# A change to a kernel

A Trainium2 kernel in Tile. Each change is traced through the code before it is run; then its result is given, and at the end why.

## The inputs

From the reference program:

~~~python
D_MODEL = 1024
BATCH = 1
SEQ = 512
DEPTH = 4
DEC_BATCH = 1
DEC_SEQ = 64
PAST_LEN = 128
CHUNK = 64
N_MIXERS = 3
N_RG = (DEPTH + 2) // 3
N_SWA = (DEPTH + 1) // 3
N_FOX = DEPTH // 3
D_FF = 4 * D_MODEL
HEAD_DIM = 64
N_HEADS = D_MODEL // HEAD_DIM
SWA_KV_HEADS = 4
SWA_GROUP = N_HEADS // SWA_KV_HEADS
WINDOW = 128
WIN_CHUNKS = WINDOW // CHUNK
FOX_Q_BLOCK = 128
LRU_WIDTH = D_MODEL
LRU_BLOCKS = 4
LRU_BLOCK_W = LRU_WIDTH // LRU_BLOCKS
CONV_WIDTH = 4
LRU_C = 8.0
N_BUCKETS = 32
MAX_DISTANCE = 128
ALPHA = (2.0 * DEPTH) ** 0.25
BETA = (8.0 * DEPTH) ** -0.25
LN_EPS = 1e-5
ATTN_SCALE = HEAD_DIM ** -0.5
kernel_name = "hybrid_streaming_encoder_step"
~~~

The reference program's inputs, by name, type and shape:

~~~text
x_prompt: float32 [1, 512, 1024]
x_sample: float32 [1, 64, 1024]
state_rg_conv: float32 [2, 1, 3, 1024]
state_rg_h: float32 [2, 1, 1024]
cache_swa_k: float32 [1, 1, 128, 4, 64]
cache_swa_v: float32 [1, 1, 128, 4, 64]
cache_fox_k: float32 [1, 1, 128, 16, 64]
cache_fox_v: float32 [1, 1, 128, 16, 64]
cache_fox_logf: float32 [1, 1, 128, 16]
ln_gain: float32 [4, 2, 1024]
ln_bias: float32 [4, 2, 1024]
ffn_w_up: float32 [4, 1024, 4096]
ffn_w_down: float32 [4, 4096, 1024]
rg_w_in: float32 [2, 1024, 2048]
rg_conv_w: float32 [2, 4, 1024]
rg_conv_b: float32 [2, 1024]
rg_gate_w: float32 [2, 4, 256, 512]
rg_gate_b: float32 [2, 4, 512]
rg_lambda: float32 [2, 1024]
rg_w_out: float32 [2, 1024, 1024]
swa_w_qkv: float32 [1, 1024, 1536]
swa_sinks: float32 [1, 16]
swa_w_out: float32 [1, 1024, 1024]
rel_bias_table: float32 [32, 16]
fox_w_in: float32 [1, 1024, 3088]
fox_b_f: float32 [1, 16]
fox_w_out: float32 [1, 1024, 1024]
~~~

## The kernel

This version passes the check below. Parts that the changes do not touch are left out, as marked.

~~~python
from contextlib import ExitStack
# ... lines 2 to 8 stand in the diff
ALU = mybir.AluOpType
PSUM = bass.MemoryType.PSUM
DRAM = bass.MemoryType.DRAM
P = 128
C = 8
TP = 512
TS = 64
T = TP + TS
NH = T // 2
RT = 580
SO = 515
SLOT = 584
# ... lines 21 to 26 left out
FREE = (AF.Copy, AF.Identity, AF.Square, AF.Relu)
# ... lines 28 to 30 left out
_n = 0
for _name, _w in (("lng", 64), ("lnb", 64), ("cw", 64), ("cb", 16), ("gbr", 16), ("gbi", 16),
                  ("lam", 16), ("h0", 16), ("cst", 48), ("sink", 24), ("bf", 16)):
    _cols[_name] = _n
    _n += _w
NPAR = _n
# ... lines 37 to 58 left out
SIDX = {n: i for i, n in enumerate(SLICES)}
class Load:
    RATE = {"vector": (1.4, 105), "scalar": (1.02, 110), "gpsimd": (2.5, 120)}
    LAT = 150.0
    def __init__(self):
        self.now = 0.0
        self.t = {n: 0.0 for n in self.RATE}
        self.dma = [0.0, 0.0, 0.0]
        self.written, self.used = {}, {}
        self.func = None
    def cost(self, name, n):
        a, b = self.RATE[name]
        return a * n + b
    def pick(self, n, *names):
        return min(names, key=lambda e: max(self.t[e], self.now) + self.cost(e, n))
    def region(self, x):
        s, ap = x.offset, x.ap
        if x.space != DRAM:
            s, ap = s % ap[0][0], ap[1:]
        runs = [(s, s + 1)]
        for d, n in reversed(ap):
            lo, hi = runs[0][0], runs[-1][1]
            if d == 0 or n == 1:
                continue
            if len(runs) == 1 and d <= hi - lo or n * len(runs) > 16:
                runs = [(lo, hi + d * (n - 1))]
            else:
                runs = [(p + d * i, q + d * i) for i in range(n) for p, q in runs]
        return x.tensor.name, runs
    def ready(self, *xs, by=None):
        t = 0.0
        for x in xs:
            k, runs = self.region(x)
            for lo, hi in runs:
                t = max([t] + [w + (e != by) * self.LAT for a, b, w, e in self.written.get(k, ()) if a < hi and lo < b])
        return t
    def account(self, outs, ins, t, e=None):
        for x in ins:
            k = x.tensor.name
            self.used[k] = max(self.used.get(k, 0.0), t)
        for x in outs:
            k, runs = self.region(x)
            w = self.written.get(k, [])
            for lo, hi in runs:
                w = [v for v in w if v[0] < lo or v[1] > hi]
            self.written[k] = w + [(lo, hi, t, e) for lo, hi in runs]
    def reuse(self, old, new):
# ... lines 106 to 121 stand in the diff
            else:
                c = load.cost(name, n) + (5.4 * n if op == "reciprocal" else 0.0) + 95.0 * (len(outs) - 1)
                if name == "scalar" and a[1] not in FREE and a[1] != load.func:
# ... lines 125 to 135 stand in the diff
        for x in out.shape:
            n *= x
        d[0] = max(d[0], load.ready(src, out)) + 60.0
# ... lines 139 to 151 stand in the diff
        self.at = self.out = None
class Net:
    def __init__(self, ctx, tc, a):
        self.tc, self.nc, self.a = tc, Core(tc.nc), a
# ... lines 156 to 163 stand in the diff
        self.tacc = 0.0
        self.pint, self.rot, self.nrot = PINT, ROT, 0
        self.ndma = self.nsplit = self.npe = 0
        self.pend, self.lows = [], []
        self.wst, self.wt, self.turns = {}, {}, {}
    def nm(self, n):
        self.uid += 1
        return f"{n}_{self.uid}"
    def slot(self, n, dt=F32, shape=None):
        return self.sb.tile(shape or [P, SLOT], dt, name=self.nm(n), tag="slot", bufs=self.nslot)
    def half(self, n, dt=F32):
        return self.sb.tile([P, NH + 4], dt, name=self.nm(n), tag="half", bufs=12)
    def tiny(self, n):
        return self.sb.tile([P, 8], F32, name=self.nm(n), tag="tiny", bufs=14)
    def psum(self, tag):
        old = self.turns.get(tag, [])[-2:]
        if len(old) == 2:
            for o in list(self.pend):
                if o.out is None and any(isinstance(x, bass.AP) and x.tensor.name == old[0].tensor.name for x in o.on):
                    self.force(o)
        return self.turn(self.ps.tile([P, 512], F32, name=self.nm(tag), tag=tag, bufs=2), tag, 2)
    def turn(self, t, tag, n):
        h = self.turns.setdefault(tag, [])
        self.load.reuse(h[-n] if len(h) >= n else None, t)
        h.append(t)
        return t
    def pmain(self):
        self.nrot += 1
        return self.psum(self.rot[self.nrot % len(self.rot)])
    paux = pmain
    def par(self, name, i=0, w=1):
# ... lines 195 to 201 stand in the diff
        t = self.turn(self.sb.tile([P, 1024], F32, name=self.nm("ws"), tag="ws", bufs=STG), "ws", STG)
        n = 1024 // parts
        for k in range(parts):
            self.nc.sync.dma_start(t[:, n * k:n * k + n], self.a["w"][self.todo[i]][:, n * k:n * k + n])
            if k < parts - 1:
                yield
        self.wst[i] = t
        self.ndma += 1
    def op(self, f, engines, n, on=(), due=0.0):
        o = Op(f, engines, n, on, due)
        self.pend.append(o)
        self.pend.sort(key=lambda o: o.due)
# ... lines 214 to 220 stand in the diff
                self.force(d)
        if o.out is None:
            self.emit(o)
    def since(self, o):
        if o.at is None:
            if any(isinstance(d, Op) and d.out is None for d in o.on):
                return None
            o.at = self.load.ready(*[x for d in o.on for x in (d.out if isinstance(d, Op) else (d,))])
        return o.at
    def react(self):
        ld = self.load
        while True:
            self.start_jobs()
            for o in self.pend:
                at = self.since(o)
                if at is None:
                    continue
                e = ld.pick(o.n, *o.engines)
                if ld.t[e] <= ld.now + self.horizon and at <= max(ld.t[e], ld.now) + self.slack:
                    self.emit(o)
# ... lines 241 to 245 left out
    def split_ops(self, i, k, f, on, due, engines=DP, read=None):
        e = {}
        def hi(eng):
# ... lines 249 to 251 left out
        def lo(eng):
            l = self.slot("wl", F32R)
            eng.tensor_tensor(l[:, :512], f(), e["h"][:, :512].bitcast(F32), op=ALU.subtract)
            self.wt.setdefault(i, {})[k] = (e["h"], l)
# ... lines 256 to 258 left out
        a = self.op(hi, ("scalar",), 512, on, due - 10)
        self.wops[i, k] = self.op(lo, engines, 512, [a], due)
# ... lines 261 to 266 left out
    def wsplit(self, i, k, engines=DP, due=0.0):
        self.readers.setdefault(i, 2)
        f = self.wst[i][:, 512 * k:512 * k + 512]
        self.split_ops(i, k, lambda: f, [f], due, engines, (i, 1))
    def wpair(self, i, k, due=0.0):
        self.readers.setdefault(i, 7)
        part = lambda n, q: self.wst[i + n][:, 512 * q:512 * q + 512]
        raw = self.sums.setdefault(i, {})
        def tt(n, x, y, op, due):
            on = [raw[v][0] if isinstance(v, int) else v for v in (x, y)]
            get = lambda v: raw[v][1]["t"][:, :512] if isinstance(v, int) else v
            e = {}
            def f(eng):
                e["t"] = self.slot("ss")
                eng.tensor_tensor(e["t"][:, :512], get(x), get(y), op=op)
                self.was_read(i, 2)
                return [e["t"][:, :512]]
            raw[n] = (self.op(f, self.DP, 512, on, due), e)
        if k == 5:
            tt(5, part(1, 0), part(1, 1), ALU.add, due - 30)
# ... lines 287 to 297 left out
    def plan(self):
        self.jobs, self.sums, i = [], {}, 0
        while i < len(self.todo):
            kind, l, m = SLICES[self.todo[i]]
# ... lines 302 to 307 left out
        self.jpos = {(i, k): n for n, (i, k, _) in enumerate(self.jobs)}
        self.njob = self.nused = 0
        self.wops, self.readers, self.dues = {}, {}, {}
    def load_more(self):
        while self.ndma < len(self.todo) and self.ndma < self.nsplit + STG:
            for _ in self.stage():
                pass
    def next_job(self):
        i, k, last = self.jobs[self.njob]
        assert last < self.ndma
        (self.wsplit if k < 2 and last == i else self.wpair)(i, k, due=self.due_of(self.njob))
        self.njob += 1
        return self.wops[i, k]
    def due_of(self, n):
        d = self.dues.get(self.jobs[n][:2])
        if d is None:
            d = self.npe + 24.0 * (n - self.nused)
        return d
    def start_jobs(self):
        self.load_more()
        while self.njob < len(self.jobs) and self.njob < self.nused + 2 * self.ring:
            i, k, last = self.jobs[self.njob]
            if last >= self.ndma or i >= self.cap:
                return
            self.next_job()
    def feed(self, upto=-1):
# ... lines 334 to 337 left out
        while True:
# ... lines 339 to 341 left out
            i, k, last = self.jobs[self.njob]
            if last >= self.ndma:
                assert self.njob > upto
                return
            if self.njob <= upto or i < self.cap and self.njob < self.nused + 2 * self.ring and (
                    self.njob < self.nused + 2 * self.near or self.njob < 24 or
                    n < 2 * self.burst and self.load.ready(self.wst[last]) <= self.load.now):
# ... lines 349 to 358 left out
    def piece(self, i, k):
        n = self.jpos[i, k]
        if self.reacting:
            while self.njob <= n:
                self.load_more()
                self.next_job()
            if self.wops[i, k].out is None:
                self.force(self.wops[i, k])
        elif k not in self.wt.get(i, ()):
            self.feed(n)
        return self.wt[i][k]
    def done(self, *names):
# ... lines 371 to 376 left out
    def task(self, g):
        self.bg.append(g)
    def later(self, f, *on):
        self.mid.append((self.load.ready(*on) + self.margin, f))
    margin = 100.0
    def pump(self, force=False):
        mid, self.mid = self.mid, []
        for t, f in mid:
            if force or t <= self.load.now:
                f()
            else:
                self.mid.append((t, f))
        for g in list(self.bg):
            try:
                next(g)
            except StopIteration:
                self.bg.remove(g)
    def drain(self, tasks=None):
        while any(g in self.bg for g in (tasks if tasks is not None else self.bg)):
            self.pump(True)
    def step(self, mms, n, evac, ps=None, start=True, stop=True, resume=False):
        nc = self.nc
        ps = self.pmain() if ps is None else ps
        last = len(mms) - 1
# ... lines 401 to 414 left out
    def wmm(self, w, js, rhs):
        out = []
        for j, (rh, rl) in zip(js, rhs):
            hi, lo = (x[j // 4][:, (j % 4) * P:(j % 4) * P + P] for x in w)
# ... lines 419 to 484 left out
    def ln_task(self, half, idx, final=False):
# ... lines 486 to 554 left out
    def res_evac(self, m, first, last, lnidx, final=False):
# ... lines 556 to 577 left out
    def out_evac(self, half, m, first, last, lnidx, ps, final=False):
# ... lines 579 to 584 left out
    def out_step(self, half, name, m, pairs, rhs, first, last, lnidx, final=False):
# ... lines 586 to 610 left out
    def ffn(self, i, final=False):
# ... lines 612 to 617 left out
        for b in range(4):
# ... lines 619 to 652 left out
                def f(half, ps):
                    x = {}
                    def u():
                        if "u" not in x:
                            x["u"] = self.half("u")[:, :NH]
                        return x["u"]
                    square(m, half, u, [ps[:, :NH]], lambda: ps[:, :NH])
                    if half == 1:
                        self.ndown += 1
                        if b == 0 and self.ndown % 2 == 0:
                            self.ring = self.ring_ffn - self.ndown // 2 * (self.ring_ffn - self.ring_str) / 4
# ... lines 664 to 667 left out
            def sums(m, half, x, y, op):
                e = {}
                def add(eng):
                    e["u"] = self.half("u")[:, :NH]
                    eng.tensor_tensor(e["u"], x[:, :NH], y.out[0], op=op)
                    return [e["u"]]
                square(m, half, lambda: e["u"], [self.op(add, ("vector",), NH, [x[:, :NH], y], -1.0)])
            def unit(g):
# ... lines 676 to 683 left out
                def run(p):
                    hi, lo = self.piece(i0, p)
                    mms = []
                    for j, (rh, rl) in enumerate(rhs_of[p]()):
                        wh, wl = (t[:, j * P:j * P + P] for t in (hi, lo))
                        mms += [(wh, rh), (wh, rl), (wl, rh)]
                    n = bank[p]
                    if p in (1, 2, 4, 5):
                        x[n] = self.pmain()
                    elif p == 6:
                        self.force(x[1])
                    elif p == 7:
                        self.force(x[6])
                    elif p == 3:
                        self.force(x[5])
                    def copy(eng):
                        v = self.half("v")[:, :NH]
                        eng.activation(v, x[n][:, :NH], AF.Copy)
                        return [v]
                    def evac(_):
                        if p in (1, 5, 4, 6):
                            x[p] = self.op(copy, ("scalar",), NH, [x[n][:, :NH]], -2.0)
                        elif p == 2:
                            sums(2 * g, 0, x["w"], x[1], ALU.add)
                        elif p == 7:
                            sums(2 * g + 1, 1, x["z"], x[5], ALU.add)
                            sums(2 * g + 1, 0, x["z"], x[4], ALU.subtract)
                        elif p == 3:
                            sums(2 * g, 1, x["y"], x[6], ALU.add)
                    self.step(mms, NH, evac, x[n], p in (1, 2, 4, 5), True, p in (3, 6, 7))
                    self.used(i0, p)
# ... lines 715 to 734 left out
            last = None
            for g in range(4):
                run = unit(g)
# ... lines 738 to 746 left out
                last = run
# ... lines 748 to 763 left out
            if b < 3:
                order = [(1, 0), (1, 1)] + [(h, m) for m in range(2, 8) for h in (0, 1)]
            else:
                order = [(0, m) for m in range(2, 8)] + [(1, m) for m in range(8)]
# ... lines 768 to 775 left out
    def ffn_order(self, i):
# ... lines 777 to 780 left out
        for b in range(4):
# ... lines 782 to 791 left out
            seq = [(0, 1), (0, 2), (0, 5), (0, 4), (0, 6)]
# ... lines 793 to 815 left out
    def split_out(self, name, rhs, lnidx, second):
        def run(half, kh, j):
            for mm in range(2):
                self.out_step(half, name(kh, j), 2 * j + mm, [(4 * mm + c, 4 * kh + c) for c in range(4)], rhs,
                              kh == 0, kh == 1, lnidx)
            if half == 1:
                self.done(name(kh, j))
# ... lines 823 to 836 left out
    def rglru(self, l, lnidx):
# ... lines 838 to 840 left out
        def conv(m):
# ... lines 842 to 850 left out
            h, lo = self.slot("ch", F32R), self.slot("cl", F32R)
# ... lines 852 to 862 left out
            def f(half, ps):
                if half == 0:
                    up[m] = self.slot("up")
                    nc.gpsimd.memset(up[m][:, 0:3], 0.0)
                    nc.gpsimd.tensor_copy(up[m][:, SO:SO + 3], self.par("cst", (l * 8 + m) * 3, 3))
                    nc.gpsimd.memset(up[m][:, SO + 3 + TS:SLOT], 0.0)
                    nc.scalar.activation(up[m][:, 3:3 + NH], ps[:, :NH], AF.Copy)
                else:
                    k = TP - NH
                    copy(up[m][:, 3 + NH:3 + TP], ps[:, :k], k)
                    copy(up[m][:, SO + 3:SO + 3 + TS], ps[:, k:NH], TS)
                    self.task(conv(m))
# ... lines 875 to 921 left out
            def f(half, ps):
                if half == 0:
                    G[m] = self.slot("G")
                copy(G[m][:, half * NH:(half + 1) * NH], ps[:, :NH], NH)
                if half == 1:
                    G2.add(m)
# ... lines 928 to 939 left out
        def late():
# ... lines 941 to 974 left out
        ps = []
# ... lines 976 to 1004 left out
    def setup(self, nslot, todo=None):
        nc = self.nc
        self.nslot = nslot
        self.todo = list(range(len(SLICES))) if todo is None else todo
# ... lines 1009 to 1021 left out
        self.acc = [None, None]
# ... lines 1023 to 1035 left out
        for _ in range(9):
# ... lines 1037 to 1040 left out
        for _ in first:
# ... lines 1042 to 1044 left out
        for _ in range(2):
# ... lines 1046 to 1093 left out
class Net2(Net):
# ... lines 1095 to 1104 left out
    def _att(self):
        self.vready = False
        while self.att_on or self.units or self.flight:
            new = self.units.pop(0) if self.units and self.vready else None
            old = self.flight
            at = lambda n: [u for age, u in old if age == n]
            if new:
                new["qk"]()
            for u in at(2):
                self.transp(u)
            for u in at(3):
                u["av"]()
            for u in at(1):
                u["sc"]()
            if new:
                new["mx"]()
            for u in at(2):
                self.tevac(u)
            for u in at(3):
# ... lines 1124 to 1129 left out
    def att_finish(self):
        self.att_on = False
        while self.units or self.flight:
# ... lines 1133 to 1135 left out
    def qk3x(self, items, start=True, stop=True):
        nc = self.nc
        for i, (a, b) in enumerate(((0, 0), (0, 1), (1, 0))):
            for out, q, k in items:
# ... lines 1140 to 1142 left out
        def f(half, ps):
            if half == 0:
                store[m] = (self.slot("qh", F32R), self.slot("ql", F32R))
            s = slice(half * NH, (half + 1) * NH)
            qh, ql = store[m]
            nc.scalar.activation(qh[:, s], ps[:, :NH], AF.Copy, scale=0.125)
            nc.vector.scalar_tensor_tensor(ql[:, s], ps[:, :NH], 0.125, qh[:, s].bitcast(F32), op0=ALU.mult,
                                           op1=ALU.subtract)
        return f
    def q_sample(self, q):
        nc = self.nc
        qs = self.sb.tile([P, 2, P], F32R, name=self.nm("qs"), tag="qs", bufs=2)
# ... lines 1155 to 1160 left out
    def split2(self, hi, lo, src, eng):
        nc = self.nc
        nc.scalar.activation(hi, src, AF.Copy)
        eng.tensor_tensor(lo, src, hi.bitcast(F32), op=ALU.subtract)
# ... lines 1165 to 1172 left out
    def wait_o(self, ps):
        for p in ps:
            while p not in self.O:
                self.pump(True)
    def transp(self, u):
        u["t"] = [self.psum("t") for _ in range(2)]
# ... lines 1179 to 1198 left out
    def bias_setup(self):
# ... lines 1200 to 1204 left out
        for _ in range(16):
            yield
        ps = self.paux()
# ... lines 1208 to 1216 left out
    def swa(self, lnidx):
# ... lines 1218 to 1222 left out
        kc = self.slot("kc", shape=[P, 2, P])
        nc.sync.dma_start(kc, self.a["skc"])
        kcs = self.slot("kcs", F32R, shape=[P, 2, 2, P])
        self.split2(kcs[:, 0], kcs[:, 1], kc, nc.vector)
        ko = self.slot("ko", shape=[P, 2, 256])
# ... lines 1228 to 1232 left out
            def f(half, ps):
                if half == 0:
                    Kt[g] = (self.slot("kh", F32R), self.slot("kl", F32R))
                s = slice(half * NH, (half + 1) * NH)
                kh, kl = Kt[g]
                nc.scalar.activation(kh[:, s], ps[:, :NH], AF.Copy)
                nc.vector.tensor_tensor(kl[:, s], ps[:, :NH], kh[:, s].bitcast(F32), op=ALU.subtract)
                if half == 1:
                    nc.scalar.activation(ko[:, g, 0:P], ps[:, 384 - NH:TP - NH], AF.Copy)
                    nc.scalar.activation(ko[:, g, P + 64:256], ps[:, TP - NH:NH], AF.Copy)
                    if g == 1:
                        nc.sync.dma_start(self.a["swk"], ko)
            return f
        def bias_load(p):
            bt = self.slot("bt", shape=[P, 2, 256])
# ... lines 1248 to 1256 left out
        def bias_band(p):
            bt = B[p][0]
            nc.gpsimd.tensor_tensor(bt, bt, band[:, :256].unsqueeze(1).to_broadcast([P, 2, 256]), op=ALU.add)
        def pair(p):
# ... lines 1261 to 1264 left out
            def unit(d):
                regions = [(0, 2, 128, 0, 256), (256, 3, 256, 0, 256)] if d else [(128, 0, 0, 128, 128), (256, 1, 0, 0, 256)]
                u = {"n": (512, 512)}
                ops = [(2 * h + i, h, r[0], r[4], r[3]) for h in range(2) for i, r in enumerate(regions)]
                if d == 0:
                    ops += [(4, 0, 0, P, None), (5, 1, 0, P, None)]
                n = len(ops)
                def qk():
# ... lines 1273 to 1276 left out
                    u["s"] = [self.psum("s") for _ in range(2)]
                    for col, b, k0, _, w in regions:
                        self.qk3x([(u["s"][h][:, col:col + w], [q[i][64 * h:64 * h + 64, P * b:P * b + P] for i in range(2)],
                                    [k[i][64 * h:64 * h + 64, k0:k0 + w] for i in range(2)]) for h in range(2)])
                    if d == 0:
                        qq = [x["qs"][:, i] for i in range(2)]
                        self.qk3x([(u["s"][0][:, 0:P], qq, [kcs[:, i, g] for i in range(2)])])
                        self.qk3x([(u["s"][1][:, 0:P], qq, [k[i][:, TP - 64:T] for i in range(2)])])
                def mx():
                    bt, bs = B[p]
                    mx, nm, es, den = (self.tiny(x) for x in ("mx", "nm", "es", "den"))
                    u["nm"] = nm
                    pt = [self.slot("pt", shape=[P, 512]) for _ in range(2)]
                    u.update(pt=pt, es=es, den=den)
                    for i, h, c, w, bc in ops:
                        bb = bs[:, P * h:P * h + P] if bc is None else bt[:, h, bc:bc + w]
                        nc.vector.tensor_tensor_reduce(pt[h][:, c:c + w], u["s"][h][:, c:c + w], bb, 1.0, NEG,
                                                       ALU.add, ALU.max, mx[:, i:i + 1])
                    sk = nsk[:, 3 * p:3 * p + 2].unsqueeze(2).to_broadcast([P, 2, 2])
                    m4 = lambda t: t[:, 0:4].rearrange("p (h b) -> p h b", b=2)
                    nc.vector.scalar_tensor_tensor(m4(nm), m4(mx), -1.0, sk, op0=ALU.mult, op1=ALU.min)
                    nc.vector.tensor_tensor(m4(es), m4(nm), sk, op=ALU.subtract)
                    if d == 0:
                        sks = nsk[:, 3 * p + 2:3 * p + 3]
                        nc.vector.tensor_tensor(nm[:, 4:5], mx[:, 4:5], mx[:, 5:6], op=ALU.max)
                        nc.vector.scalar_tensor_tensor(nm[:, 4:5], nm[:, 4:5], -1.0, sks, op0=ALU.mult, op1=ALU.min)
                        nc.vector.tensor_tensor(es[:, 4:5], nm[:, 4:5], sks, op=ALU.subtract)
                def ex():
                    pt, nm, es, den = u["pt"], u["nm"], u["es"], u["den"]
                    for i, h, c, w, _ in ops:
                        o = pt[h][:, c:c + w]
                        nc.scalar.activation(o, o, AF.Exp, bias=nm[:, min(i, 4):min(i, 4) + 1], accum_out=den[:, i:i + 1])
                    ne = min(n, 5)
                    nc.scalar.activation(es[:, :ne], es[:, :ne], AF.Exp)
                def sc():
                    den, es = u["den"], u["es"]
                    ne = min(n, 5)
                    if d == 0:
                        nc.vector.tensor_tensor(den[:, 4:5], den[:, 4:5], den[:, 5:6], op=ALU.add)
                    nc.vector.tensor_tensor(den[:, :ne], den[:, :ne], es[:, :ne], op=ALU.add)
                    nc.vector.reciprocal(den[:, :ne], den[:, :ne])
                    for i, h, c, w, _ in ops:
                        self.scale(u, "p" if h else "v", h, c, w, min(i, 4))
                def av():
# ... lines 1321 to 1323 left out
                    for _, b, _, _, _ in regions:
                        js = [(1, 0)] if b == 0 else [(2 * (b % 2), b - 1), (2 * (b % 2) + 1, b)]
                        for i, (j, t) in enumerate(js):
# ... lines 1327 to 1335 left out
                u.update(qk=qk, mx=mx, ex=ex, sc=sc, av=av)
# ... lines 1337 to 1341 left out
        for m in range(8):
# ... lines 1343 to 1346 left out
            qi.append((("sq", 0, m), ev))
        vt = [self.slot("v", shape=[P, 2, 256]) for _ in range(3)]
# ... lines 1349 to 1365 left out
        for half in range(2):
# ... lines 1367 to 1375 left out
            else:
# ... lines 1377 to 1381 left out
                self.done(("sv", 0, 0), ("sv", 0, 1))
# ... lines 1383 to 1387 left out
    def fox(self, lnidx):
# ... lines 1389 to 1412 left out
        def fev(t, ps):
            nc.vector.tensor_tensor(zt[:, 16 * t:16 * t + 16], ps[:, 256:272], self.par("bf", 0, 16), op=ALU.add)
            if t == 4:
                self.task(ftask())
        def ftask():
# ... lines 1418 to 1425 left out
            for _ in self.log1p(a_, a_, t1_, t2_):
                pass
# ... lines 1428 to 1434 left out
            while not f:
# ... lines 1436 to 1439 left out
            sc = lambda o, d, i: nc.vector.tensor_tensor_scan(o, one[:16, :d.shape[1]], d, i, op0=ALU.mult, op1=ALU.add)
# ... lines 1441 to 1446 left out
            for src, c0, n in ((cc, 0, T), (cs, T, 256)):
                hi, lo = self.slot("fh", F32R), self.slot("fl", F32R)
                self.split2(hi[:16, :n], lo[:16, :n], src[:16, :n], nc.vector)
                nc.sync.dma_start(crow[:, 0, c0:c0 + n], hi[:16, :n].bitcast(F32))
                nc.sync.dma_start(crow[:, 1, c0:c0 + n], lo[:16, :n].bitcast(F32))
            prep(0)
            for _ in range(5):
# ... lines 1454 to 1458 left out
            def f(half, ps):
                if half == 0:
                    Kt[m] = (self.slot("kh", F32R), self.slot("kl", F32R))
                    kf[0] = self.slot("kf")
                s = slice(half * NH, (half + 1) * NH)
                kh, kl = Kt[m]
                nc.scalar.activation(kh[:, s], ps[:, :NH], AF.Copy)
                nc.vector.tensor_copy(kf[0][:, s], ps[:, :NH])
                nc.gpsimd.tensor_tensor(kl[:, s], kf[0][:, s], kh[:, s].bitcast(F32), op=ALU.subtract)
                if half == 1:
                    nc.sync.dma_start(self.a["fxk"][:, m, :], kf[0][:, :T])
            return f
        def cache(p):
            kc[p] = self.half("kc")
            nc.sync.dma_start(kc[p][:, :P], self.a["fkc"][:, p])
            VC[p] = self.sb.tile([P, P], F32, name=self.nm("vc"), tag="vc", bufs=3)
# ... lines 1475 to 1494 left out
        def pair(p):
            q, k = Q[p], Kt[p]
            x = {}
            def unit(blocks, sample):
# ... lines 1499 to 1503 left out
                ops = [(2 * i + h, h, r[1], r[2]) for i, r in enumerate(regs) for h in range(2)]
# ... lines 1505 to 1531 left out
                def mx():
# ... lines 1533 to 1538 left out
                def ex():
                    pt, nm, den = u["pt"], u["nm"], u["den"]
                    for i, h, c0, w in ops:
                        nc.scalar.activation(pt[h][:, c0:c0 + w], u["s"][h][:, c0:c0 + w], AF.Exp, bias=nm[:, i:i + 1],
                                             accum_out=den[:, i:i + 1])
# ... lines 1544 to 1572 left out
            def f(half, ps):
                self.q_evac(Q, m)(half, ps)
                if half == 1:
                    pair(m)
            return f
        def vproj(g, ts=range(5)):
            n = 2 if g else 4
            ws = [self.weight(("fv", g, j)) for j in range(n)]
            if ts[0] == 0:
                vt = [self.slot("v", shape=[P, 2, 256]) for _ in range(3)]
# ... lines 1583 to 1600 left out
            if t == 4:
                self.done(*(("fv", g, j) for j in range(n)))
# ... lines 1603 to 1625 left out
def _tiles(w, k0, nk, m0, nm):
    import numpy as np
# ... lines 1628 to 1631 left out
def pack(inp):
    import numpy as np
    g = {k: np.asarray(v) for k, v in inp.items()}
    cols = lambda heads, w: np.concatenate([np.arange(h * w, h * w + w) for h in heads])
    perm = cols(_pair_heads(), 64)
# ... lines 1637 to 1641 left out
    vf = np.zeros((1024, 512), fox.dtype)
# ... lines 1643 to 1645 left out
    W = np.empty((len(SLICES), P, 1024), fox.dtype)
    for i, (kind, l, m) in enumerate(SLICES):
# ... lines 1648 to 1675 left out
    fm = lambda x: np.ascontiguousarray(x.reshape(x.shape[0], C, P).transpose(2, 1, 0))
    chan = lambda v: np.ascontiguousarray(v.reshape(-1, C, P).transpose(2, 0, 1)).reshape(P, -1)
    x = np.concatenate([g["x_prompt"][0], g["x_sample"][0]], 0)
    prm = np.zeros((P, NPAR), x.dtype)
    def put(name, v):
        prm[:v.shape[0], _cols[name]:_cols[name] + v.shape[1]] = v
# ... lines 1682 to 1710 left out
    return {
        "w": W, "x": fm(x), "prm": prm, "ident": np.eye(P, dtype=np.float32), "band": band, "caus": caus,
# ... lines 1713 to 1719 left out
OUTS = {"y": (P, C, T), "rgc": (P, 2, C, 6), "rgh": (P, 2, C, 2), "swk": (P, 2, 256), "swv": (256, 256),
        "fxk": (P, C, T), "fxv": (T, 1024), "fxf": (16, T)}
def unpack(r):
    import numpy as np
    tok = lambda a: np.ascontiguousarray(a.transpose(2, 1, 0)).reshape(a.shape[2], C * P)
# ... lines 1725 to 1737 left out
def program(tc, a):
    with ExitStack() as ctx:
        ctx.enter_context(tc.manual_schedule())
        n = Net2(ctx, tc, a)
        n.setup(66)
        n.rglru(0, 0)
        n.task(n.bias_setup())
        n.ffn(0)
        n.swa(2)
        n.ffn(1)
        n.fox(4)
        n.ffn(2)
        n.rglru(1, 6)
# ... lines 1751 to 1756 stand in the diff
    from concourse.bass_utils import run_bass_kernel_spmd as _run
    nc = _bacc.Bacc("TRN2", target_bir_lowering=False, num_devices=1)
    arrays = pack(inputs)
    a = {n: nc.dram_tensor(n, v.shape, mybir.dt.from_np(v.dtype), kind="ExternalInput").ap() for n, v in arrays.items()}
    outs = {n: nc.dram_tensor("o_" + n, s, F32, kind="ExternalOutput").ap() for n, s in OUTS.items()}
    with _tile.TileContext(nc) as tc:
        program(tc, {**a, **outs})
    r = _run(nc, [arrays], core_ids=[0])
    return unpack({n: r.results[0]["o_" + n] for n in OUTS})
~~~

## The check

Each version is built for the chip and then run in the instruction-level simulator with its race detector on. The run must end, and the outputs must be finite and agree with the reference within bounds. A version can fail by a data race, a semaphore race, a deadlock, NaN or inf, wrong values, a read of memory that it has not written, or a refusal by the build. The simulator fills memory that was never written with NaN and refuses most reads of bytes that still belong to an earlier tile. Tile gives a tile its slot at its first write; tiles of one tag take their slots in the order in which the code first writes them, while other ready work may be reordered; a deadlock over slots is found when the kernel is built.

## Change 1, to the kernel above

~~~diff
--- before.py
+++ after.py
@@ -2,7 +2,7 @@
 import concourse.bass as bass
 import concourse.tile as tile
 from concourse import mybir
-from concourse._compat import with_exitstack
+from concourse.tensor_handle import PSumTensorHandle, SBTensorHandle
 F32 = mybir.dt.float32
 F32R = mybir.dt.float32r
 AF = mybir.ActivationFunctionType
@@ -106,16 +106,17 @@
         if old is not None:
             self.written[new.tensor.name] = [(0, 1 << 30, max(self.used.get(old.tensor.name, 0.0), self.ready(old)), None)]
 class Engine:
-    def __init__(self, nc, load, name):
-        self._e, self._l, self._n = getattr(nc, name), load, name
+    def __init__(self, core, *names):
+        self._c, self._l, self._names = core, core.load, names
     def __getattr__(self, op):
-        f, load, name = getattr(self._e, op), self._l, self._n
+        core, load, names = self._c, self._l, self._names
         def call(out, *a, **k):
             outs = [out] + [v for n, v in k.items() if n == "accum_out"]
             ins = [x for x in list(a) + [v for n, v in k.items() if n != "accum_out"] if isinstance(x, bass.AP)]
             n = 1
             for x in (ins[0] if op == "tensor_reduce" else out).shape[1:]:
                 n *= x
+            name = names[0] if len(names) == 1 else load.pick(n, *names)
             dep = load.ready(*ins, out, by=name)
             if name == "tensor":
                 end = load.now = max(load.now, dep) + n / 2.4 * (1 if a[0].dtype == F32R or op == "transpose" else 4) + 11.5
@@ -125,11 +126,11 @@
                     load.func, c = a[1], c + 1283.0
                 end = load.t[name] = max(load.t[name], dep) + c
             load.account(outs, ins, end, name)
-            return f(out, *a, **k)
+            core.plan.add([(e, op) for e in names], out, a, k, outs, ins, n)
         return call
 class Queue:
-    def __init__(self, nc, load):
-        self._e, self._l = nc.sync, load
+    def __init__(self, core):
+        self._c, self._l = core, core.load
     def dma_start(self, out, src):
         load, d = self._l, self._l.dma
         n = 4
@@ -139,13 +140,270 @@
         d[1] = max(d[0], d[1]) + 475.0
         d[2] = max(d[2], d[1] + 650.0) + n / 360.0
         load.account([out], [src], d[2] + 1000.0)
-        return self._e.dma_start(out, src)
+        self._c.plan.add([("sync", "dma_start")], out, (src,), {}, [out], [src], n)
 class Core:
     def __init__(self, nc):
-        self.load = Load()
+        self.load, self.plan = Load(), Plan(nc)
         for n in ("tensor", "vector", "scalar", "gpsimd"):
-            setattr(self, n, Engine(nc, self.load, n))
-        self.sync = Queue(nc, self.load)
+            setattr(self, n, Engine(self, n))
+        self.sync = Queue(self)
+    def any(self, *names):
+        return Engine(self, *names)
+class Tile:
+    def __init__(self, pool, shape, dt, name, tag, bufs):
+        self.pool, self.shape, self.dt, self.name, self.tag, self.bufs = pool, shape, dt, name, tag, bufs
+        self.real, self.ops, self.left, self.idx = None, [], 0, 0
+    def get(self):
+        if self.real is None:
+            self.real = self.pool.tile(self.shape, self.dt, name=self.name, tag=self.tag, bufs=self.bufs)
+        return self.real
+class Pool:
+    def __init__(self, pool, plan, handle):
+        self.pool, self.plan, self.handle = pool, plan, handle
+    def tile(self, shape, dt, name, tag, bufs):
+        self.plan.tile(Tile(self.pool, shape, dt, name, tag, bufs))
+        return self.handle(name=name, shape=shape, dtype=dt).ap()
+class Item:
+    __slots__ = ("alts", "out", "a", "k", "n", "pe", "pred", "succ", "tiles", "late", "at", "wait", "end", "seq", "func", "r32", "cols")
+class Plan:
+    LAT = {"tensor": 230.0, "vector": 110.0, "scalar": 110.0, "gpsimd": 130.0, "sync": 0.0}
+    AHEAD = 1
+    def __init__(self, nc):
+        self.nc, self.items, self.tiles, self.tags, self.acc = nc, [], {}, {}, {}
+    def tile(self, t):
+        self.tags.setdefault(t.tag, []).append(t)
+        self.tiles[t.name] = t
+    def region(self, x):
+        s, ap = x.offset, x.ap
+        p0, p1 = 0, 1
+        if x.space != DRAM:
+            p0 = s // ap[0][0]
+            p1 = p0 + ap[0][1]
+        return p0, p1, Load.region(None, x)[1]
+    def add(self, alts, out, a, k, outs, ins, n):
+        o = Item()
+        o.alts, o.out, o.a, o.k, o.n, o.seq = alts, out, a, k, n, len(self.items)
+        o.pe = alts[0][0] == "tensor"
+        o.pred, o.succ, o.tiles = set(), [], []
+        o.at = o.end = None
+        o.func = a[1] if alts[0][0] == "scalar" and a[1] not in FREE else None
+        o.r32 = o.pe and (a[0].dtype == F32R or alts[0][1] == "transpose")
+        o.cols = a[0].shape[-1] if o.pe else 0
+        rw = [(x, False) for x in ins] + [(x, True) for x in outs]
+        if o.pe and k.get("start") is False:
+            rw.append((out, False))
+        for x, w in rw:
+            name = x.tensor.name
+            t = self.tiles.get(name)
+            if t is not None and t not in o.tiles:
+                o.tiles.append(t)
+                t.ops.append(o)
+                t.left += 1
+            p0, p1, runs = self.region(x)
+            rec = self.acc.setdefault(name, [])
+            keep = []
+            for r in rec:
+                q0, q1, lo, hi, other, ow = r
+                if other is not o and (w or ow) and p0 < q1 and q0 < p1 and any(l < hi and lo < h for l, h in runs):
+                    o.pred.add(other)
+                    if w and p0 <= q0 and q1 <= p1 and any(l <= lo and hi <= h for l, h in runs):
+                        continue
+                keep.append(r)
+            self.acc[name] = keep + [(p0, p1, l, h, o, w) for l, h in runs]
+        self.items.append(o)
+    def cost(self, o, alt):
+        e, op = alt
+        n = o.n
+        if e == "tensor":
+            return max(n / 2.4 + 11.5, 110.0 if o.cols > 64 else 56.0) if o.r32 else max(4 * n / 2.4, 4 * 27.0) + 11.5
+        if e == "scalar":
+            return 1.02 * n + 110.0 + (95.0 if "accum_out" in o.k else 0.0)
+        if e == "gpsimd":
+            return 2.5 * n + 120.0 if op == "tensor_tensor" else 1.2 * n + 100.0
+        if e == "sync":
+            return 60.0
+        if op == "scalar_tensor_tensor":
+            return 1.85 * n + 90.0
+        return (6.8 if op == "reciprocal" else 1.35) * n + 100.0
+    def lat(self, p, o):
+        e, f = p.alts[0][0], o.alts[0][0]
+        return 0.0 if e == f == "tensor" else 40.0 if e == f else self.LAT[e]
+    def run(self):
+        items = self.items
+        for g, q in self.tags.items():
+            self.tags[g] = q = sorted((t for t in q if t.ops), key=lambda t: t.ops[0].seq)
+            for i, t in enumerate(q):
+                t.idx = i
+        for o in items:
+            o.wait = len(o.pred)
+            for p in o.pred:
+                p.succ.append(o)
+        extra = {}
+        for q in self.tags.values():
+            for t in q:
+                if t.idx >= t.bufs and t.ops:
+                    u = q[t.idx - t.bufs]
+                    for x in u.ops:
+                        if x.seq < t.ops[0].seq:
+                            extra.setdefault(x, []).append(t.ops[0])
+        clock = 0.0
+        nominal = {}
+        for o in items:
+            if o.pe:
+                nominal[o] = clock
+                clock += self.cost(o, o.alts[0])
+        for o in reversed(items):
+            c = min(self.cost(o, x) for x in o.alts)
+            if o.alts[0][0] == "sync":
+                c += 2600.0 + o.n / 360.0
+            late = nominal[o] if o.pe else clock + 20000.0 + 0.001 * o.seq
+            for x in o.succ + extra.get(o, []):
+                if not o.pe:
+                    late = min(late, x.late - self.lat(o, x) - c)
+            o.late = late
+        self.simulate()
+    def simulate(self):
+        import heapq
+        from bisect import bisect_left
+        names = ("tensor", "scalar", "vector", "gpsimd", "sync")
+        free = {n: 0.0 for n in names}
+        cand = {n: [] for n in names}
+        func = [None]
+        dma = [0.0, 0.0]
+        room = {g: q[0].bufs for g, q in self.tags.items()}
+        todo = {g: [t.idx for t in q] for g, q in self.tags.items()}
+        heap = [(0.0, 0, None)]
+        count = 1
+        pes = [o for o in self.items if o.pe]
+        head = 0
+        done = set()
+        def offer(o):
+            for e, _ in o.alts:
+                cand[e].append(o)
+        def gets(o):
+            for t in o.tiles:
+                if t.left > 0 and t.tag_free:
+                    g = todo[t.tag]
+                    if room[t.tag] < 1 + bisect_left(g, t.idx):
+                        return False
+            return True
+        for q in self.tags.values():
+            for t in q:
+                t.tag_free = True
+        for o in self.items:
+            o.at = 0.0
+            if not o.wait:
+                offer(o)
+        order = []
+        left = len(self.items)
+        while left:
+            now, _, rel = heapq.heappop(heap)
+            if rel is not None:
+                room[rel] += 1
+            while heap and heap[0][0] <= now:
+                _, _, rel = heapq.heappop(heap)
+                if rel is not None:
+                    room[rel] += 1
+            again = True
+            while again:
+                again = False
+                for e in names:
+                    if free[e] > now:
+                        continue
+                    best, key = None, None
+                    soon = None
+                    if e == "tensor":
+                        while head < len(pes) and pes[head].end is not None:
+                            head += 1
+                        last = pes[min(head + self.AHEAD, len(pes)) - 1].seq if head < len(pes) else -1
+                    for o in cand[e]:
+                        if e == "tensor" and o.seq > last:
+                            continue
+                        if o.at > now:
+                            soon = o.at if soon is None else min(soon, o.at)
+                            continue
+                        k = (o.late + (1500.0 if o.func and o.func != func[0] else 0.0), o.seq)
+                        if (key is None or k < key) and gets(o):
+                            best, key = o, k
+                    if best is None:
+                        if soon is not None:
+                            heapq.heappush(heap, (soon, count, None))
+                            count += 1
+                        continue
+                    o = best
+                    alt = next(x for x in o.alts if x[0] == e)
+                    c = self.cost(o, alt)
+                    if len(o.alts) > 1 and e == "gpsimd":
+                        v = max(free["vector"], now) + self.cost(o, o.alts[0])
+                        for x in cand["vector"]:
+                            if x is not o and x.at <= now and x.late <= o.late and gets(x):
+                                v += self.cost(x, x.alts[0])
+                        if v <= now + c:
+                            soon = max(free["vector"], now + 50.0)
+                            heapq.heappush(heap, (soon, count, None))
+                            count += 1
+                            continue
+                    if o.func and o.func != func[0]:
+                        func[0] = o.func
+                        c += 1283.0
+                    o.alts = [alt]
+                    end = now + c
+                    free[e] = end
+                    if e == "sync":
+                        dma[0] = max(now + 60.0, dma[0]) + 475.0
+                        dma[1] = max(dma[1], dma[0] + 650.0) + o.n / 330.0
+                        end = dma[1] + 1000.0
+                    o.end = end
+                    order.append(o)
+                    left -= 1
+                    for x, _ in o.alts:
+                        pass
+                    for n in names:
+                        if o in cand[n]:
+                            cand[n].remove(o)
+                    for t in o.tiles:
+                        if t.tag_free:
+                            t.tag_free = False
+                            room[t.tag] -= 1
+                            todo[t.tag].remove(t.idx)
+                            t.until = 0.0
+                        t.left -= 1
+                        t.until = max(t.until, end + self.LAT[e])
+                        if not t.left:
+                            heapq.heappush(heap, (t.until, count, t.tag))
+                            count += 1
+                    for x in o.succ:
+                        x.wait -= 1
+                        x.at = max(x.at, end + self.lat(o, x))
+                        if not x.wait:
+                            offer(x)
+                    heapq.heappush(heap, (free[e], count, None))
+                    count += 1
+                    again = True
+            if left and not heap:
+                for n in names:
+                    print(n, free[n], [(x.alts, x.seq, x.at, [(t.name, t.left, t.tag_free) for t in x.tiles], gets(x)) for x in cand[n]][:6])
+                for o in [o for o in self.items if o.end is None][:4]:
+                    print("E", o.seq, o.alts, o.wait, o.at, [(t.name, t.tag, t.idx, t.left, t.tag_free, bisect_left(todo[t.tag], t.idx)) for t in o.tiles], gets(o), o in cand[o.alts[0][0]])
+                print("L", len([t for t in self.tags["slot"] if t.left and not t.tag_free]), [(t.name, t.idx, t.left) for t in self.tags["slot"] if t.left and not t.tag_free and t.idx > 1590], [(t.name, t.idx, [x.seq for x in t.ops][:3]) for t in self.tags["slot"] if t.tag_free][:6])
+                print(room, {g: v[:4] for g, v in todo.items()}, [(x.seq, x.wait) for x in pes[head:head + 2]])
+            assert heap or not left, "no engine can go on"
+        self.order = order
+        for o in order:
+            self.emit(o)
+    def emit(self, o):
+        def real(x):
+            if not isinstance(x, bass.AP):
+                return x
+            t = self.tiles.get(x.tensor.name)
+            if t is None:
+                return x
+            r = t.get()
+            if x.dtype != r.dtype:
+                r = r.bitcast(x.dtype)
+            return bass.AP(tensor=r.tensor, offset=x.offset, ap=x.ap)
+        e, op = o.alts[0]
+        getattr(getattr(self.nc, e), op)(real(o.out), *[real(x) for x in o.a], **{n: real(x) for n, x in o.k.items()})
 class Op:
     def __init__(self, f, engines, n, on, due):
         self.f, self.engines, self.n, self.on, self.due = f, engines, n, on, due
@@ -156,8 +414,8 @@
         self.load = self.nc.load
         pool = lambda n, **k: ctx.enter_context(tc.tile_pool(name=n, bufs=1, **k))
         self.per = pool("per")
-        self.sb = pool("sb")
-        self.ps = pool("ps", space=PSUM)
+        self.sb = Pool(pool("sb"), self.nc.plan, SBTensorHandle)
+        self.ps = Pool(pool("ps", space=PSUM), self.nc.plan, PSumTensorHandle)
         self.dr = pool("dr", space=DRAM)
         self.uid = 0
         self.bg, self.mid = [], []
@@ -195,7 +453,7 @@
         c = _cols[name] + i
         return self.prm[:, c:c + w]
     def pick(self, n, *names):
-        return getattr(self.nc, self.load.pick(n, *names))
+        return self.nc.any(*names)
     ring, cap = 6, 10 ** 6
     def stage(self, parts=1):
         i = self.ndma
@@ -214,7 +472,7 @@
         return o
     def emit(self, o):
         self.pend.remove(o)
-        o.out = o.f(self.pick(o.n, *o.engines))
+        o.out = o.f(self.nc.any(*o.engines))
     def force(self, o):
         for d in o.on:
             if isinstance(d, Op) and d.out is None:
@@ -1751,6 +2009,7 @@
         n.states()
         n.ffn(3, final=True)
         n.finish()
+        n.nc.plan.run()
 def kernel(**inputs):
     import concourse.bacc as _bacc
     import concourse.tile as _tile
~~~

### Trace

1. The diff, hunk by hunk.
   - Imports: `with_exitstack` goes, two tensor handle classes come.
   - `Engine`: takes several engine names. Instead of `return f(out, *a, **k)` it records `core.plan.add(..., out, a, k, outs, ins, n)`.
   - `Queue`: the DMA is recorded in the same way.
   - `Core`, `Tile`, `Pool`, `Item`, `Plan`: recording, dependency sets from regions, a simulated schedule, and emission in its order. They touch every `sb` and `ps` tag (among them slot, half, tiny, ws, the PSUM tags).
   - `Net`: `sb` and `ps` become planned pools; `per` and `dr` stay real.
   - `pick` and `emit` return a multi-engine `Engine`.
   - `program`: `n.nc.plan.run()` at the end.

2. Names and handles. `Pool.tile` returns `self.handle(name=name, shape=shape, dtype=dt).ap()`. Each name is unique through `self.nm`, which increments `uid`. In `emit`, `real(x)` finds the tile by `x.tensor.name` and builds an AP with the same offset and pattern on the real tensor. F32 and F32R are both 4 bytes, so offsets agree across a bitcast. A tile from `per` is not in `self.tiles` and is returned as it is. This closes at `if t is None: return x`.

3. PE order. `last = pes[min(head + self.AHEAD, len(pes)) - 1].seq` with `AHEAD = 1` gives `pes[head].seq`, and a candidate with `o.seq > last` is skipped. With head 0 only the first matmul can go, with head 100 only number 100, and at the end only the last. Could one group's start flag clear another's bits in a new order? No: the matmul order is the program order, and the Trainium skill's PSUM page states that PSUM writes land in issue order. An accumulating matmul also records a read of its output.

4. Slots. Could a tile be taken with no slot free? `gets` requires `room[t.tag] >= 1 + bisect_left(g, t.idx)`. For "tiny", `bufs` is 14: tile index 0 needs room 1, and index 5 with all five earlier tiles untaken needs 6. A room is returned only once `t.left` is 0, so every accessor of the old tile has already been emitted. Earlier untaken tiles keep a reserve. On the printed allocator (a free pool) the emission order finds a slot. No cycle is seen.

5. Pruned records. Can a strided write drop a record that it does not really cover? `Load.region` merges more than 16 runs into one bounding range. A dropped record was first put in `o.pred`, and any later access overlapping it also overlaps the merged record of `o`, which is a write. The order survives through `o`. Closed by `o.pred.add(other)` before `continue`.

6. Which operands count as writes? In `call`: `outs = [out] + [v for n, v in k.items() if n == "accum_out"]`, and `ins` holds every AP among the positional arguments. `plan.add` makes `rw` from these two lists only. So an output passed by position after the first is recorded as a read.
   - `nc.scalar.activation(o, o, AF.Exp, ..., accum_out=den[:, i:i + 1])` passes a keyword, so den is a write. Good.
   - In `swa`, `nc.vector.tensor_tensor_reduce(pt[h][:, c:c + w], u["s"][h][:, c:c + w], bb, 1.0, NEG, ALU.add, ALU.max, mx[:, i:i + 1])` passes `mx` by position. It is the reduced maximum, an output, and goes into `ins`.

7. Does the misclassification matter? Before the change the list fed only the timing estimate, while the instruction was issued at once in program order and Tile ordered it by its own tracking. Now the list decides the order. Take the first unit with `d == 0`: `ops` has four region entries plus `(4, 0, 0, P, None)` and `(5, 1, 0, P, None)`, so six reductions name mx columns 0 to 5. All six records for mx have `w` False.

8. The next reader: `nc.vector.scalar_tensor_tensor(m4(nm), m4(mx), -1.0, sk, op0=ALU.mult, op1=ALU.min)`. For mx the test `(w or ow)` is False or False, so none of the six reductions enters `pred`. nm is new and has no records. What remains is whatever wrote `nsk`, a sink table unrelated to the scores. The later `nm[:, 4:5] = max(mx[:, 4:5], mx[:, 5:6])` has only a write-after-write edge on nm. No edge reaches the reductions there either.

9. Does another line hold it back? Both instructions are on vector, but only PE is kept in sequence; vector candidates compete by `k = (o.late + ..., o.seq)` among those with `o.at <= now`. The reductions must wait for PSUM tile `s`, its matmuls and the whole in-order PE stream before them. The negated maximum is ready once nsk is. Slot check: mx and nm are "tiny" tiles with 14 buffers, so it is admitted once fewer earlier tiny tiles are untaken than there is room. A later `late` only loses against another ready candidate; whenever vector is idle with this one ready, it is chosen. While the first score matmuls are still running, the reductions are absent from `cand["vector"]`, and the reader can go.

10. Consequence by hand. `emit` on that item calls `get()` for mx with no write yet emitted. It reads mx columns 0 to 3, written by nobody under that name: either fresh NaN bytes or bytes of an earlier tiny tile. Tile's own tracking sees the read before the write in the emitted order and gives no protection. The reductions then write mx too late. For a middle or last pair the same lines run with new tiles, so each unit repeats the exposure.

11. Remaining places, briefly. Fox's `mx` lines are left out. `tensor_tensor_scan` passes its initial value by position, a true input. The `den` and `es` chains use keyword or first-operand writes. DMA sources and destinations are listed rightly in `Queue`. Whether other left-out calls pass outputs by position cannot be seen.

12. Weighing. Slots, PE order and pruning close. The fault is the positional reduction output: the plan has no edge from the maxima to their reader, and the scheduler fills idle vector time with that reader. The expected first failure is a read of a tiny tile not yet written. The build might object to such a read first, or NaN might be what is reported, but the access itself is the unwritten read.

Verdict before the run: it reads memory that it has not written, or goes out of bounds (chance of passing: 13 in 100).

### Result

The version read memory that it had not written, or went out of bounds.

~~~text
RuntimeError: Attempt to read data for sbuf tensor mx_1334_98 (id: 21) accessed memory that's uninitialized
~~~

## Trying a fix

Steps 6 to 10 found it: `mx_1334_98` is the planned `mx` tile, read before its reductions. The plan must record the last positional operand of `tensor_tensor_reduce` as a write; doing so in `Plan.add` also covers likely left-out calls of that form.

~~~diff
--- before.py
+++ after.py
@@ -190,5 +190,5 @@
         o.r32 = o.pe and (a[0].dtype == F32R or alts[0][1] == "transpose")
         o.cols = a[0].shape[-1] if o.pe else 0
-        rw = [(x, False) for x in ins] + [(x, True) for x in outs]
+        rw = [(x, alts[0][1] == "tensor_tensor_reduce" and x is a[-1]) for x in ins] + [(x, True) for x in outs]
         if o.pe and k.get("start") is False:
             rw.append((out, False))
~~~

Each reduction now records a write to its `mx` column, so the negated maximum and the maximum over columns 4 and 5 get true edges. The `Load` estimates and the recorded program stay as they were. The new edges point forward in `seq`, and `gets` keeps room for earlier tiles, so a slot deadlock is unlikely. The main risk is another unrecorded operand in left-out lines, which this early failure could have hidden. Chance of passing: 77 in 100.

The patched version passed the check.

The run confirms that recording the `mx` operand as a write ends the failure; the patched version was not run on a chip. The patch cures the fault and gives up no part of the change: the new edges are real dependences. That it also covers left-out calls is a guess, which no run tested alone. `call` could be mended too, since `load.account` still counts `mx` as an input only.

## Why change 1 failed

The deciding rule comes from the code: `plan.add` makes order edges from `outs` and `ins` alone, so an output filed as a read gives its reader no edge. The same call stands in the passing kernel, where `return f(out, *a, **k)` issued it in program order and Tile tracked it. A chip would be harmed too: the emitted program reads the maxima before they are produced, so the exponent bias comes from whatever the slot held (not run).

The trace in hindsight. The forecast was right, and by the real cause. Steps 6 to 8 decided it.

Step 8 is false in one place: "has only a write-after-write edge on nm". `m4(nm)` covers columns 0 to 3, run (0, 4), while `nm[:, 4:5]` is run (4, 5). They do not overlap, so that maximum has no edge on nm either and is freer than stated.

The result settles the doubt in step 12: the simulator reported the read, not the build and not NaN. Step 11 left the fox `mx` lines open because they are left out. The patched version changes `Plan.add`, which would serve such calls there as well, so its pass does not tell whether fox had the same slip. The printed `swa` lines show the fault on their own.

To carry over. When a change replaces program-order issue with a scheduler built on recorded reads and writes, check for each call that every output operand, positional ones included, is recorded as a write.
